# A change to a kernel

A Trainium2 kernel in Tile. Each change is traced through the code before it is run; then its result is given, and at the end why.

## The inputs

From the reference program:

~~~python
D_MODEL = 1024
BATCH = 1
SEQ = 512
DEPTH = 1
D_POOL = D_MODEL
POOL_GROUPS = 4
POOL_GROUP_DIM = D_POOL // POOL_GROUPS
POOL_WINDOWS = (2, 4, 8, 16)
D_MLSTM = D_MODEL
MLSTM_HEADS = 4
HEAD_DIM = D_MLSTM // MLSTM_HEADS
N_DIRS = 2
CONV_WIDTH = 5
CHUNK = 128
N_BRANCHES = 2
EPS = 1e-6
NEG_INIT = -1e30
SPLIT_SIZES = (D_POOL, D_POOL, D_MLSTM, D_MLSTM, D_MLSTM, D_MLSTM, D_MLSTM,
               2 * N_DIRS * MLSTM_HEADS, D_MODEL, D_MODEL)
D_IN = 2 * D_POOL + 5 * D_MLSTM + 2 * N_DIRS * MLSTM_HEADS + N_BRANCHES * D_MODEL
DEPTH_2 = 2
HEAD_DIM_2 = 64
A_Q_HEADS = 6
A_KV_HEADS = 2
WINDOW = 128
B_HEADS = 6
MOBA_BLOCK = 256
MOBA_TOPK = 3
MOBA_Q_CHUNK = 64
C_HEADS = 12
FOX_Q_BLOCK = 128
MEM_HEADS = 4
MEM_LEN = 256
EVEN_MIX = (A_Q_HEADS + B_HEADS + MEM_HEADS) * HEAD_DIM_2
ODD_MIX = (C_HEADS + MEM_HEADS) * HEAD_DIM_2
EVEN_IN = sum(EVEN_SPLIT)
ODD_IN = sum(ODD_SPLIT)
N_ALIBI = A_Q_HEADS + B_HEADS
NEG = -1e30
SCALE = HEAD_DIM_2 ** -0.5
def setup_inputs(seed=0):
    out = dict(first_inputs(seed))
    for name, value in second_inputs(seed + 1).items():
        if name != "x":
            out[name + "_2"] = value
    return out
def setup_inputs(seed=0):
    import zlib
    import numpy as np
    out = dict(_drawn_inputs(seed))
    spreads = {}
    factors = {'conv_qk_b': 8.0,
     'b_igate': 8.0,
     'e_norm_2': 8.0,
     'e_qk_norm_2': 8.0,
     'e_sinks_2': 5.937,
     'e_mem_norm_2': 8.0,
     'o_norm_2': 8.0,
     'o_qk_norm_2': 8.0,
     'o_mem_norm_2': 8.0}
    for name, (base, spread) in spreads.items():
        noise = np.random.default_rng([zlib.crc32(name.encode()), seed]).standard_normal(out[name].shape)
        drawn = base * np.exp(spread * noise) if base else spread * noise
        out[name] = __import__('jax').numpy.asarray(drawn.astype(out[name].dtype))
    for name, factor in factors.items():
        out[name] = (out[name] * factor).astype(out[name].dtype)
    return out
~~~

## The kernel

This version passes the check below. Parts that the changes do not touch are left out, as marked.

~~~python
from collections import deque
from contextlib import ExitStack
import concourse.bass as bass
import concourse.tile as tile
from concourse import mybir
F32 = mybir.dt.float32
F32R = mybir.dt.float32r
BF16 = mybir.dt.bfloat16
I32 = mybir.dt.int32
AF = mybir.ActivationFunctionType
OP = mybir.AluOpType
AX = mybir.AxisListType
T = 512
NT = 4
DM = 1024
KD = 8
WMAX = 272
EPS = 1e-6
BIG = 1e30
POOL_WINDOWS = (2, 4, 8, 16)
LO, HI = slice(0, 64), slice(64, 128)
def bcast_rows(ap, offset, dims):
    return bass.AP(tensor=ap.tensor, offset=ap.offset + offset, ap=[[0, 128]] + dims)
def blk(j):
    return slice(j * 128, j * 128 + 128)
def pack(sizes):
    where, used = {}, []
    for k, n in sorted(sizes.items(), key=lambda e: -e[1]):
        b = next((b for b, u in enumerate(used) if u + n <= 512), None)
        if b is None:
            b = len(used)
            used.append(0)
        where[k] = (b, used[b])
        used[b] += n
    return where, used
class Net:
    def __init__(self, tc, a, out, stop=None):
        self.tc, self.nc, self.a, self.out, self.stop = tc, tc.nc, a, out, stop
        self.active, self.waiting = [], deque()
        self.splits = iter(())
    def weight_list(self):
        a = self.a
        L = []
        def add(label, *pieces):
            L.append((label, pieces))
        w = a["w_in"][0]
        col = lambda m, c, n=256: m[:, c:c + n]
# ... lines 48 to 72 left out
        def mem(m):
            add("mk", col(m, 0))
            add("mv", col(m, 256))
# ... lines 76 to 92 left out
        self.w32 = {}
        self.dma_i = self.w_i = 0
        self.split_i = -1
    def w_dma(self):
        if self.dma_i == len(self.halves):
            return
        i, h = self.halves[self.dma_i]
        self.dma_i += 1
        t = self.wp.tile([128, 4, WMAX], F32, name="w32", bufs=3)
        c = 0
        for ap in self.wlist[i][1]:
            n = ap.shape[1]
            self.nc.sync.dma_start(t[:, :, c:c + n], ap[h * 512:(h + 1) * 512].rearrange("(k p) c -> p k c", p=128))
            c += n
        self.w32[i, h] = t
    def w_split(self, i, pool=(0, 0, 0, 0)):
# ... lines 109 to 111 left out
        wh = self.wp.tile([128, KD, WMAX], F32R, name="wh", bufs=2)
        wl = self.wp.tile([128, KD, WMAX], F32R, name="wl", bufs=2)
        self.wt = wh, wl
        for h in range(pieces[0].shape[0] // 512):
# ... lines 116 to 118 left out
            for q in range(2):
                src = t[:, 2 * q:2 * q + 2, :n]
                s = slice(4 * h + 2 * q, 4 * h + 2 * q + 2)
                nc.scalar.copy(wh[:, s, :n], src)
                (nc.gpsimd if pool[2 * h + q] else nc.vector).tensor_sub(wl[:, s, :n], src, wh[:, s, :n].bitcast(F32))
                if q:
                    self.w_dma()
                yield
    def w(self, label):
        i = self.w_i
        assert self.wlist[i][0] == label, (self.wlist[i][0], label)
        if self.split_i != i:
            self.splits = self.w_split(i)
        for _ in self.splits:
            pass
        r = self.wt
        self.w_i = i + 1
        if i + 1 < len(self.wlist):
            self.split_i = i + 1
            self.splits = self.w_split(i + 1)
        return r
    def tick(self):
        next(self.splits, None)
        if self.waiting and len(self.active) < 3 and (not self.active or self.active[-1][1] >= 4):
            self.active.append([self.waiting.popleft(), 0])
        for ch in list(self.active):
            ch[1] += 1
            try:
                next(ch[0])
            except StopIteration:
                self.active.remove(ch)
    def drain(self):
        while self.active or self.waiting:
            self.tick()
    def chain(self, g):
        self.waiting.append(g)
    def psum(self, tag):
        tag, bufs = ("mm", 3) if tag == "mm" else ("att", 5)
        return self.pp.tile([128, 512], F32, name=tag, tag=tag, bufs=bufs)
    def units_ct(self, w, x, nk=KD, k0=0):
        wh, wl = w
        xh, xl = x
        mm = self.nc.tensor.matmul
        for c in range(2):
            ps = self.psum("mm")
            for k in range(nk):
                if k == nk // 2:
                    self.tick()
                a, b = wh[:, k0 + k, blk(c)], wl[:, k0 + k, blk(c)]
                mm(ps, a, xh[:, k, :], start=(k == 0), stop=False)
                mm(ps, a, xl[:, k, :], start=False, stop=False)
                mm(ps, b, xh[:, k, :], start=False, stop=(k == nk - 1))
            yield c, ps
            self.tick()
    def mm_tc(self, ps, w, x, t, n=256, order=range(KD), first=True, last=True):
        wh, wl = w
        xh, xl = x
        mm = self.nc.tensor.matmul
        for i, k in enumerate(order):
            end = last and i == len(order) - 1
            mm(ps, xh[:, k, blk(t)], wh[:, k, :n], start=(first and i == 0), stop=False, skip_group_check=True)
            mm(ps, xh[:, k, blk(t)], wl[:, k, :n], start=False, stop=False, skip_group_check=True)
            mm(ps, xl[:, k, blk(t)], wh[:, k, :n], start=False, stop=end, skip_group_check=True)
    def units_tc(self, w, x, nt=NT, order=range(KD), before={}, tag="mm"):
        for tp in range(nt // 2):
            ps = self.psum(tag).rearrange("p (a b) -> p a b", a=2)
            for tt in range(2):
                t = 2 * tp + tt
                if t in before:
                    before[t]()
                self.mm_tc(ps[:, tt, :], w, x, t, order=order)
                if not tt:
                    self.tick()
            yield tp, ps
            self.tick()
    def units_t(self, w, x, n=256, order=range(KD), before={}):
        for t in range(NT):
            if t in before:
                before[t]()
            ps = self.psum("att")[:, :n]
            self.mm_tc(ps, w, x, t, n=n, order=order)
            yield t, ps
            self.tick()
    def split(self, h, l, src):
        self.nc.scalar.copy(h, src)
        self.nc.vector.tensor_sub(l, src, h.bitcast(F32))
    def rstd(self, pool, ss, n, cols, name):
        r = pool.tile([128, cols], F32, name=name, bufs=3)
        g = self.nc.gpsimd
        g.tensor_scalar(r, ss, 1.0 / n, EPS, op0=OP.mult, op1=OP.add)
        g.tensor_tensor(r, r, self.mhalf[:, :cols], op=OP.pow)
        return r
    def load_g(self, pool, ap, bufs=1):
        g = pool.tile([128, DM], F32, name="gb", bufs=bufs)
        self.nc.sync.dma_start(g, bcast_rows(ap, 0, [[1, DM]]))
        return g
    def norm_a(self, pool, src, gb):
        nc = self.nc
        ss = pool.tile([128, 1], F32, name="ss", bufs=2)
        self.sumsq(pool, src, ss)
        r = self.rstd(pool, ss, DM, 1, "xr")
        xn = pool.tile([128, DM], F32, name="xn", bufs=2)
        nc.vector.scalar_tensor_tensor(xn, src, r, gb, op0=OP.mult, op1=OP.mult)
        return xn
    def norm_b(self, xn, x, t):
        nc = self.nc
        xh, xl = x
        for hf in range(2):
            ps = self.psum("tp").rearrange("p (a b) -> p a b", a=4)
            for k in range(4):
                nc.tensor.transpose(ps[:, k, :], xn[:, blk(4 * hf + k)], self.ident)
            d = (slice(None), slice(4 * hf, 4 * hf + 4), blk(t))
            self.split(xh[d], xl[d], ps)
    def sumsq(self, pool, src, acc):
        junk = pool.tile([128, 1024], F32, name="junk", bufs=1)
        self.nc.scalar.activation(junk[:, :src.shape[-1]], src, AF.Square, accum_out=acc)
    def consts(self):
        nc, cp = self.nc, self.cp
        self.ident = ident = cp.tile([128, 128], F32, name="ident")
# ... lines 238 to 242 left out
        self.mhalf = cp.tile([128, 8], F32, name="mhalf")
        nc.vector.memset(self.mhalf, -0.5)
        self.ones = cp.tile([1, 128], F32, name="ones")
        nc.vector.memset(self.ones, 1.0)
        self.identb = cp.tile([128, 128], BF16, name="identb")
        nc.vector.tensor_copy(self.identb, ident)
        self.maskb = cp.tile([128, 128], BF16, name="maskb")
# ... lines 250 to 252 left out
    def param_cols(self, rp):
        nc, a, cp = self.nc, self.a, self.cp
        r1 = rp.tile([128, 128], F32, name="r1")
# ... lines 256 to 260 left out
        r2 = rp.tile([16, 128], F32, name="r2")
        nc.vector.memset(r2, 0.0)
        for hf in range(2):
            nc.sync.dma_start(r2[0:6, hf * 64:hf * 64 + 64], a["e_qk_norm_2"].rearrange("o n d -> (o n) d"))
            nc.sync.dma_start(r2[6:10, hf * 64:hf * 64 + 64], a["o_qk_norm_2"].rearrange("o n d -> (o n) d"))
        yield
        ps = self.psum("tp")
        nc.tensor.transpose(ps[:, 0:128], r1, self.ident)
        nc.tensor.transpose(ps[:, 128:144], r2, self.ident[:16, :16])
        c1 = cp.tile([128, 144], F32, name="c1")
        nc.vector.tensor_copy(c1, ps[:, :144])
        c2 = cp.tile([128, 48], F32, name="c2")
# ... lines 273 to 283 left out
    def layer1(self):
        tc, nc, a = self.tc, self.nc, self.a
        right, st = ExitStack(), ExitStack()
        pool = lambda s, name, **kw: s.enter_context(tc.tile_pool(name=name, bufs=1, reuse_waits="tile", **kw))
        big = lambda p, n: (p.tile([128, KD, T], F32R, name=n + "h"), p.tile([128, KD, T], F32R, name=n + "l"))
        x = big(pool(right, "x1T", side="right"), "x")
        with tc.tile_pool(name="zz", bufs=1, reuse_waits="tile") as zp:
            hp = pool(st, "heads")
            self.vt = (hp.tile([128, NT, 258], F32R, name="vh"), hp.tile([128, NT, 258], F32R, name="vl"))
# ... lines 293 to 295 left out
            self.qpad = [hp.tile([128, T + 4], F32, name=f"qpad{c}") for c in range(2)]
# ... lines 297 to 299 left out
            with tc.tile_pool(name="pre", bufs=1, reuse_waits="tile", side="right") as pre, tc.manual_schedule():
# ... lines 301 to 309 left out
            with tc.tile_pool(name="pool", bufs=1, reuse_waits="tile") as pl:
# ... lines 311 to 315 left out
        for c in range(4):
# ... lines 317 to 319 left out
            for e in range(2):
                t = m2[:, e, :]
                nc.vector.tensor_add(t, t, self.m1[:, e, :])
                h, l = self.mg[0][:, 2 * c + e, :], self.mg[1][:, 2 * c + e, :]
                nc.scalar.activation(h, t, AF.Copy, scale=0.5)
                nc.vector.scalar_tensor_tensor(l, t, 0.5, h.bitcast(F32), op0=OP.mult, op1=OP.subtract)
        right.close()
    def start1(self, pre, hp, x):
        nc, a = self.nc, self.a
        xt = [pre.tile([128, DM], F32, name=f"xt{t}") for t in range(NT)]
        load = lambda t: nc.sync.dma_start(xt[t], a["x"][0, blk(t), :])
        grow = pre.tile([1, DM], F32, name="grow")
# ... lines 332 to 341 left out
        gc = hp.tile([128, NT, 128], F32, name="gcol")
        nc.gpsimd.memset(gc, 0.0)
        self.gwide = [hp.tile([128, 640], F32, name=n, tag=n)[:, :T] for n in ("pH0", "pH1", "pH2", "pH3", "pL0")]
        nc.gpsimd.memset(self.gwide[1][0:64], 1.0)
        nc.gpsimd.memset(self.gwide[3], 0.0)
        nc.gpsimd.memset(self.gwide[4], 0.0)
        gps = [self.psum("tp") for _ in range(2)]
        for hf in range(2):
            nc.tensor.matmul(gps[hf], self.ones, grow[:, 512 * hf:512 * hf + 512], start=True, stop=True)
        ss = pre.tile([128, NT, 2], F32, name="ss")
        junk = pre.tile([128, DM], F32, name="junk")
        half = lambda hf: slice(512 * hf, 512 * hf + 512)
        xn, pt, ps = {}, {}, {}
        def square(t):
            if t == 0:
                nc.scalar.activation(junk[:, half(0)], xt[t][:, half(0)], AF.Square, accum_out=ss[:, t, 0:1])
                nc.vector.tensor_tensor_reduce(out=junk[:, half(1)], in0=xt[t][:, half(1)], in1=xt[t][:, half(1)],
                                               op0=OP.mult, op1=OP.add, scale=1.0, scalar=0.0,
                                               accum_out=ss[:, t, 1:2])
                nc.gpsimd.tensor_tensor(ss[:, t, 0:1], ss[:, t, 0:1], ss[:, t, 1:2], op=OP.add)
            else:
                nc.scalar.activation(junk, xt[t], AF.Square, accum_out=ss[:, t, 0:1])
        def norm(t):
            r = self.rstd(pre, ss[:, t, 0:1], DM, 1, "xr")
            xn[t] = pre.tile([128, DM], F32, name="xn", bufs=2)
            for hf in range(2):
                nc.vector.scalar_tensor_tensor(xn[t][:, half(hf)], xt[t][:, half(hf)], r, gps[hf],
                                               op0=OP.mult, op1=OP.mult)
        def turn(t):
            for hf in range(2):
                pt[t, hf] = self.psum("tp").rearrange("p (a b) -> p a b", a=4)
                for k in range(4):
                    nc.tensor.transpose(pt[t, hf][:, k, :], xn[t][:, blk(4 * hf + k)], self.ident)
        def xsplit(t, hf):
            d = (slice(None), slice(4 * hf, 4 * hf + 4), blk(t))
            self.split(x[0][d], x[1][d], pt[t, hf])
        def mm(t, k0, k1):
            if not k0:
                ps[t] = self.psum("mm")[:, :272]
            self.mm_tc(ps[t], w, x, t, n=272, order=range(k0, k1), first=not k0, last=k1 == KD)
        def evac(t):
            p = ps[t]
            self.split(self.vt[0][:, t, :256], self.vt[1][:, t, :256], p[:, :256])
            nc.vector.tensor_copy(gc[:, t, :].rearrange("p (k d h) -> p k d h", k=2, d=2)[:, :, :, 0:4],
                                  p[:, 256:272].rearrange("p (d k h) -> p k d h", d=2, k=2))
        square(0)
        norm(0)
        turn(0)
        self.split_i, self.splits = 0, self.w_split(0, (0, 0, 0, 1))
        next(self.splits)
        square(1)
        xsplit(0, 0)
        next(self.splits)
        xsplit(0, 1)
        w = self.wt
        norm(1)
        mm(0, 0, 4)
        turn(1)
        next(self.splits)
        next(self.splits)
        assert self.w("v0") is w
        mm(0, 4, 8)
        square(2)
        for hf in range(2):
            xsplit(1, hf)
        norm(2)
        for t in range(1, NT):
            mm(t, 0, 2)
            evac(t - 1)
            self.tick()
            if t + 1 < NT:
# ... lines 413 to 425 left out
    def gates(self, hp, gc):
        nc, a = self.nc, self.a
        gbias = hp.tile([128, 1], F32, name="gbias")
# ... lines 429 to 433 left out
        ps = self.psum("tp")
# ... lines 435 to 455 left out
        for _ in range(8):
            yield
        ps = self.psum("tp").rearrange("p (a b c) -> p a b c", a=2, b=4)
# ... lines 459 to 461 left out
        cc = hp.tile([128, 2, 4, 64], F32, name="ccol")
# ... lines 463 to 465 left out
    def conv_silu(self, hp, ps, ch, dst, c):
        nc = self.nc
        qp = self.qpad[c]
        nc.scalar.copy(qp[:, 2:T + 2], ps)
        acc = hp.tile([128, T], F32, name="acc", bufs=2)
        nc.scalar.activation(acc, ps, AF.Identity, scale=self.conv_w(2, ch), bias=self.conv_b(ch))
        for j in (0, 1, 3, 4):
            nc.vector.scalar_tensor_tensor(acc, qp[:, j:j + T], self.conv_w(j, ch), acc, op0=OP.mult, op1=OP.add)
        th = qp[:, 2:T + 2]
        nc.scalar.activation(th, acc, AF.Tanh, scale=0.5)
        nc.vector.scalar_tensor_tensor(acc, th, 1.0, acc, op0=OP.add, op1=OP.mult)
        self.split(dst[0][:, c, :], dst[1][:, c, :], acc)
    def head_units(self, hp, h, x, yb):
        nc = self.nc
        pair = lambda n: (hp.tile([128, 2, T], F32R, name=n + "h"), hp.tile([128, 2, T], F32R, name=n + "l"))
        q, k = pair("q"), pair("k")
        for c, ps in self.units_ct(self.w(f"q{h}"), x):
            self.conv_silu(hp, ps, 2 * h + c, q, c)
        G = hp.tile([128, NT, 256], F32, name="G", bufs=2)
        for tp, ps in self.units_tc(self.w(f"o{h}"), x):
            nc.scalar.activation(G[:, 2 * tp:2 * tp + 2, :], ps, AF.Tanh, scale=0.5)
        for c, ps in self.units_ct(self.w(f"k{h}"), x):
            self.conv_silu(hp, ps, 8 + 2 * h + c, k, c)
        for tp, ps in self.units_tc(self.w(f"z{h}"), x):
            s = slice(2 * tp, 2 * tp + 2)
            tz = hp.tile([128, 2, 256], F32, name="tz", bufs=1)
            nc.scalar.activation(tz, ps, AF.Tanh, scale=0.5)
            nc.vector.scalar_tensor_tensor(tz, tz, 1.0, ps, op0=OP.add, op1=OP.mult)
            nc.vector.scalar_tensor_tensor(G[:, s, :], G[:, s, :], 1.0, tz, op0=OP.add, op1=OP.mult)
# ... lines 495 to 499 left out
    def mlstm(self, hp, h, q, k, G, yb):
        nc = self.nc
        mm = nc.tensor.matmul
        vh, vl = self.vt
        mb = hp.tile([128, 2, T], F32, name="mb", bufs=1)
        nc.sync.dma_start(mb, bcast_rows(self.mscr, h * T, [[32 * T, 2], [1, T]]))
        pH, pL = [], []
        for i in range(NT):
            ps = self.psum("att")
            for kt in range(2):
                mm(ps, k[0][:, kt, blk(i)], q[0][:, kt, :], start=(kt == 0), stop=False)
                mm(ps, k[0][:, kt, blk(i)], q[1][:, kt, :], start=False, stop=False)
                mm(ps, k[1][:, kt, blk(i)], q[0][:, kt, :], start=False, stop=(kt == 1))
            nf, nb = T - 128 * i, 128 * (i + 1)
            dd = hp.tile([128, 640], F32, name="dd", bufs=2)
            nc.scalar.activation(dd[:, :nf], mb[:, 0, 128 * i:], AF.Exp, scale=-1.0, bias=self.ccol(i, 0, h))
            nc.scalar.activation(dd[:, nf:], mb[:, 1, :nb], AF.Exp, scale=-1.0, bias=self.ccol(i, 1, h))
            nc.gpsimd.affine_select(out=dd[:, 0:128], in_=dd[:, 0:128], pattern=[[1, 128]], compare_op=OP.is_ge,
                                    fill=0.0, base=0, channel_multiplier=-1)
# ... lines 519 to 522 left out
            h_ = hp.tile([128, 640], F32R, name=f"pH{i}")
            l_ = hp.tile([128, 640], F32R, name=f"pL{i}")
            self.split(h_, l_, dd)
            pH.append(h_)
            pL.append(l_)
            yield
        yield
        hbs = {}
        for j in range(NT):
            po = []
            for d in range(2):
                p = self.psum("att")
                ii = range(j + 1) if d == 0 else range(j, NT)
                for i in ii:
                    c = 128 * (j - i) if d == 0 else T - 128 * i + 128 * j
                    cs = slice(c, c + 128)
                    mm(p[:, :258], pH[i][:, cs], vh[:, i, :], start=(i == ii[0]), stop=False)
                    mm(p[:, :258], pH[i][:, cs], vl[:, i, :], start=False, stop=False)
                    mm(p[:, :258], pL[i][:, cs], vh[:, i, :], start=False, stop=(i == ii[-1]))
                po.append(p)
            with self.tc.high_priority(offset=150):
                dn = hp.tile([128, 2], F32, name="dn", bufs=2)
# ... lines 545 to 549 left out
                hb = hp.tile([128, 256], F32, name="hb", bufs=4)
                hbs[j] = hb
                nc.scalar.activation(hb, po[0][:, :256], AF.Copy, scale=dn[:, 0:1])
                nc.vector.scalar_tensor_tensor(hb, po[1][:, :256], dn[:, 1:2], hb, op0=OP.mult, op1=OP.add)
                ss = hp.tile([128, 1], F32, name="hss", bufs=2)
                sq = hp.tile([128, 256], F32, name="hsq", bufs=1)
                nc.scalar.activation(sq, hb, AF.Square, accum_out=ss)
                r = self.rstd(hp, ss, 256, 1, "hr")
                nc.vector.scalar_tensor_tensor(hb, hb, r, G[:, j, :], op0=OP.mult, op1=OP.mult)
            yield
        if h < 3:
            yield
            yield
        pt = [self.psum("tp") for _ in range(2)]
        for j in range(NT):
            for c in range(2):
                nc.tensor.transpose(pt[c][:, blk(j)], hbs[j][:, blk(c)], self.ident)
            if j % 2:
                yield
        for c in range(2):
            ct = 2 * h + c
            nc.scalar.activation(yb[0][:, ct, :], pt[c], AF.Copy, scale=self.mlstm_g(ct))
            nc.vector.scalar_tensor_tensor(yb[1][:, ct, :], pt[c], self.mlstm_g(ct), yb[0][:, ct, :].bitcast(F32),
                                           op0=OP.mult, op1=OP.subtract)
    def za_units(self, zp, g, x):
        nc = self.nc
        zz = zp.tile([128, 2, T], F32, name="zz", bufs=2)
        for c, ps in self.units_ct(self.w(f"za{g}"), x):
            nc.scalar.activation(zz[:, c, :], ps, AF.Tanh, scale=0.5)
            nc.vector.scalar_tensor_tensor(zz[:, c, :], zz[:, c, :], 1.0, ps, op0=OP.add, op1=OP.mult)
        return zz
    def u_units(self, pl, g, x):
        nc = self.nc
        w = POOL_WINDOWS[g]
        r = (pl.tile([128, 2, T], F32R, name="plh", bufs=2), pl.tile([128, 2, T], F32R, name="pll", bufs=2))
        for c, ps in self.units_ct(self.w(f"u{g}"), x):
            u = pl.tile([128, 544], F32, name="u", bufs=2)
# ... lines 587 to 589 left out
            s = pl.tile([128, 544], F32, name="s1", bufs=2)
            nc.vector.tensor_add(s[:, 1:544], u[:, 0:543], u[:, 1:544])
            lo, hi, step = 1, 544, 1
            while 2 * step < w:
                n = pl.tile([128, 544], F32, name="s2", bufs=2)
# ... lines 595 to 602 left out
    def mix_units(self, w, g, pooled, zz, ya):
        nc = self.nc
        for c, ps in self.units_ct(w, pooled, nk=2, k0=2 * (g % 2)):
            z, ct = zz[:, c, :], 2 * g + c
            nc.vector.scalar_tensor_tensor(z, ps, self.pool_s(ct), z, op0=OP.mult, op1=OP.mult)
            self.split(ya[0][:, ct, :], ya[1][:, ct, :], z)
    def pool_path(self, pl, zp, mp, zz, x, ya, yb):
        nc = self.nc
        self.edge = edge = pl.tile([128, 4, 16], F32, name="edge")
# ... lines 612 to 623 left out
        for g in (2, 3):
            zz.append(self.za_units(zp, g, x))
            p.append(self.u_units(pl, g, x))
        self.m1 = self.proj_units(th, 1, 0, yb)
        w = self.w("m23")
        for g in (2, 3):
            self.mix_units(w, g, p[g - 2], zz[g - 2], ya)
    def gate_units(self, mp, br, c, x):
        th = mp.tile([128, 2, T], F32, name="mth", bufs=2)
        for e, ps in self.units_ct(self.w(f"g{'ab'[br]}{c}"), x):
            self.nc.scalar.activation(th[:, e, :], ps, AF.Tanh, scale=0.5, bias=self.merge_b(br, 2 * c + e))
        return th
    def proj_units(self, th, br, c, y):
        for e, ps in self.units_ct(self.w(f"p{'ab'[br]}{c}"), y):
            self.nc.vector.scalar_tensor_tensor(th[:, e, :], th[:, e, :], 1.0, ps, op0=OP.add, op1=OP.mult)
        return th
    def merge_half(self, mp, br, c, x, y):
        return self.proj_units(self.gate_units(mp, br, c, x), br, c, y)
    def out1(self, pool, scr):
        nc, a = self.nc, self.a
        gb = self.load_g(pool, a["norm_post_g"], bufs=3)
        X = [pool.tile([128, DM], F32, name=f"X{t}") for t in range(NT)]
        ssp = pool.tile([128, NT, 4], F32, name="ssp")
        def evac(c, t, ps):
            cs = slice(256 * c, 256 * c + 256)
            nc.vector.tensor_mul(X[t][:, cs], ps, gb[:, cs])
            self.sumsq(pool, ps, ssp[:, t, c:c + 1])
        self.out_start(self.mg, (0, 1, 2, 3, 4, 5))
        self.out_units(evac, self.mg, (6, 7))
        self.gb = self.load_g(pool, a["e_norm_2"], bufs=3)
        self.xn = {}
        for t, ps in self.units_t(self.w("out3"), self.mg):
            evac(3, t, ps)
            ss = pool.tile([128, 1], F32, name="oss", bufs=2)
            nc.vector.reduce_sum(ss, ssp[:, t, :], axis=AX.X)
            r = self.rstd(pool, ss, DM, 1, "or")
            xr = pool.tile([128, DM], F32, name="xres", bufs=2)
# ... lines 661 to 666 left out
    def mem_prep(self, pool, g):
        nc = self.nc
        self.memT = m = (pool.tile([128, KD, 256], F32R, name="memh"), pool.tile([128, KD, 256], F32R, name="meml"))
        gb = self.load_g(pool, g, bufs=3)
        def load(t):
            mt = pool.tile([128, DM], F32, name="memx", bufs=1)
            nc.sync.dma_start(mt, self.a["mem_2"][0, blk(t), :])
            return mt
        mt = load(0)
        for t in range(2):
            for _ in range(2 if t else 5):
                yield
            xn = self.norm_a(pool, mt, gb)
            if not t:
                mt = load(1)
            for _ in range(3):
                yield
            self.norm_b(xn, m, t)
    def boundary(self, pool, X, x):
# ... lines 686 to 688 left out
        for _, ps in self.units_tc(w, m, nt=2):
            self.mem_kn = self.head_norm(ps)
        def turn(t):
            self.norm_b(self.xn.pop(t), x, t)
            if t + 2 < NT:
                self.xn[t + 2] = self.norm_a(pool, X[t + 2], self.gb)
        w = self.w("mv")
        for _, ps in self.units_tc(w, m, nt=2, before={1: lambda: turn(0)}):
            self.mem_v = self.memp.tile([128, 2, 256], F32, name="memv")
# ... lines 698 to 700 left out
    def head_norm(self, ps):
        na, w = ps.shape[1:]
        qn = self.hn.tile([128, 2, w], F32, name=f"qn{w}", bufs=4)
        self.head_norm_to(qn[:, :na, :], ps)
        return qn
    def head_norm_to(self, qn, ps):
# ... lines 707 to 710 left out
        sq = pool.tile([128, 2, 256], F32, name="sq", bufs=1)
        nc.scalar.activation(sq[:, :na, :w], ps, AF.Square)
        ss = pool.tile([128, 8], F32, name="qss", bufs=2)
        heads = lambda t: t.rearrange("p a (h d) -> p a h d", d=64)
        nc.vector.reduce_sum(ss[:, :n].rearrange("p (a h) -> p a h", a=na), heads(sq[:, :na, :w]), axis=AX.X)
        r = self.rstd(pool, ss[:, :n], 64, n, f"qr{n}")
        nc.vector.tensor_tensor(heads(qn), heads(ps),
                                r.rearrange("p (a h) -> p a h", a=na)[:, :, :, None].to_broadcast([128, na, nh, 64]),
                                op=OP.mult)
    def q_stack(self, pool, pt, g, rows=(LO, HI)):
        nc = self.nc
        r = []
        for e, src in enumerate((LO, HI)):
            hi = rows[e]
            lo = HI if hi == LO else LO
            q = pool.tile([128, T], F32R, name="qe" if e == 0 else "qo", bufs=2)
            nc.scalar.activation(q[hi], pt[src], AF.Copy, scale=g[src])
            nc.vector.scalar_tensor_tensor(q[lo], pt[src], g[src], q[hi].bitcast(F32), op0=OP.mult, op1=OP.subtract)
            r.append(q)
        return r
    def k_stack(self, pool, pt, g, nm, n=T, bufs=1):
        nc = self.nc
        ke = pool.tile([128, n], F32R, name=f"ke{nm}", bufs=bufs)
        ko = pool.tile([128, n], F32R, name=f"ko{nm}", bufs=bufs)
        kl = pool.tile([128, n], F32R, name=f"kl{nm}", bufs=bufs)
        nc.scalar.activation(ke[LO], pt[LO], AF.Copy, scale=g[LO])
        nc.scalar.activation(ko[HI], pt[HI], AF.Copy, scale=g[HI])
        nc.vector.scalar_tensor_tensor(kl[LO], pt[LO], g[LO], ke[LO].bitcast(F32), op0=OP.mult, op1=OP.subtract)
        nc.vector.scalar_tensor_tensor(kl[HI], pt[HI], g[HI], ko[HI].bitcast(F32), op0=OP.mult, op1=OP.subtract)
        nc.vector.tensor_copy(ke[HI], ke[LO].bitcast(F32))
        nc.vector.tensor_copy(ko[LO], ko[HI].bitcast(F32))
        return ke, ko, kl
    def pair_t(self, qn, c0, nt=NT):
        pt = self.psum("tp")
        for t in range(nt):
            self.nc.tensor.transpose(pt[:, blk(t)], qn[t // 2][:, t % 2, c0:c0 + 128], self.ident)
        return pt[:, :nt * 128]
    def attend(self, pool, prep, done, span, v, bias=None, sink=None, fox=False):
        nc = self.nc
        mm = nc.tensor.matmul
        yield
        qk = prep()
        yield
        yield
        spans = [span(j) for j in range(NT)]
        width = {j: s1 - s0 for j, (s0, s1) in enumerate(spans)}
        bank, used = pack(width)
        off = {j: sum(width[i] for i in range(j)) for j in range(NT)}
        tot = sum(width.values())
        ni = max(s1 for _, s1 in spans) // 128
        js = {i: [j for j in range(NT) if spans[j][0] <= i * 128 < spans[j][1]] for i in range(ni)}
        tbank, tused = pack({i: 128 * len(js[i]) for i in js})
        tbase = [sum(tused[:b]) for b in range(len(tused))]
        P = {}
        for hh in range(2):
            q, k, kl, rows = qk[hh]
            ps = [self.psum("att") for _ in used]
            view = {j: ps[bank[j][0]][:, bank[j][1]:bank[j][1] + width[j]] for j in range(NT)}
            for j in sorted(range(NT), key=lambda j: bank[j]):
                mm(view[j], q[:, blk(j)], k[:, slice(*spans[j])], start=(bank[j][1] == 0), stop=False,
                   skip_group_check=True)
            if fox:
                for j in range(NT):
                    mm(view[j][:, width[j] - 128:], self.identb, self.maskb, start=False, stop=False,
                       skip_group_check=True)
            for j in range(NT):
                mm(view[j], q[rows, blk(j)], kl[rows, slice(*spans[j])], start=False, stop=True,
                   skip_group_check=True)
            mn = pool.tile([128, NT], F32, name="mn", bufs=3)
            rs = pool.tile([128, NT], F32, name="rs", bufs=3)
            p = pool.tile([128, 1280], F32, name="p", bufs=3)
            pj = lambda j: p[:, off[j]:off[j] + width[j]]
            if bias is None:
                for b in range(len(used)):
                    j0 = [j for j in range(NT) if bank[j][0] == b]
                    nc.vector.tensor_reduce(mn[:, j0[0]:j0[-1] + 1],
                                            ps[b][:, :used[b]].rearrange("p (a b) -> p a b", a=len(j0)),
                                            axis=AX.X, op=OP.min)
            else:
                bf = bias(hh)
            for j in range(NT):
                src = view[j]
                if bias is not None:
                    nc.vector.tensor_tensor_reduce(out=pj(j), in0=src, in1=bf(j), op0=OP.add, op1=OP.min,
                                                   scale=1.0, scalar=3e38 if sink is None else sink[hh][0],
                                                   accum_out=mn[:, j:j + 1])
                    src = pj(j)
                nc.scalar.activation(pj(j), src, AF.Exp, scale=-1.0, bias=mn[:, j:j + 1], accum_out=rs[:, j:j + 1])
            if sink is not None:
                es = pool.tile([128, NT], F32, name="es", bufs=2)
# ... lines 801 to 805 left out
            P[hh] = p
            yield
        yield
        PT = {}
        for hh in range(2):
            p = P[hh]
            pt = pool.tile([128, 1280], F32, name="PT", bufs=2)
            for b in range(len(tused)):
                ps = self.psum("tp")
                for i in js:
                    if tbank[i][0] == b:
                        for n, j in enumerate(js[i]):
                            c = off[j] + i * 128 - spans[j][0]
                            o = tbank[i][1] + 128 * n
                            nc.tensor.transpose(ps[:, o:o + 128], p[:, c:c + 128], self.ident)
                dst, src = pt[:, tbase[b]:tbase[b] + tused[b]], ps[:, :tused[b]]
                if b % 2:
                    nc.vector.tensor_copy(dst, src)
                else:
                    nc.scalar.copy(dst, src)
            PT[hh] = pt
            yield
        yield
        out = self.psum("att")
        for i in js:
            c = slice(js[i][0] * 128, js[i][-1] * 128 + 128)
            o = tbase[tbank[i][0]] + tbank[i][1]
            for hh in range(2):
                mm(out[64 * hh:64 * hh + 64, c], v(hh, i), PT[hh][:, o:o + 128 * len(js[i])],
                   start=(i == 0), stop=(i == ni - 1), skip_group_check=True)
        done(out)
    def z_units(self, label, x):
        nc = self.nc
        for e, ps in self.units_ct(self.w(label), x):
            z = self.yp.tile([128, T], F32, name="zs", bufs=6)
            nc.scalar.activation(z, ps, AF.Tanh, scale=0.5)
            nc.vector.scalar_tensor_tensor(z, z, 1.0, ps, op0=OP.add, op1=OP.mult)
            yield e, z
    def gate_y(self, out, z, i):
        self.nc.vector.scalar_tensor_tensor(z, out, 0.5, z, op0=OP.mult, op1=OP.mult)
        self.split(self.y[0][:, i, :], self.y[1][:, i, :], z)
    def result(self, i):
        def done(out):
            if i in self.Z:
                self.gate_y(out, self.Z.pop(i), i)
            else:
                r = self.yp.tile([128, T], F32, name="zs", bufs=6)
                self.nc.scalar.copy(r, out)
                self.R[i] = r
        return done
    def gates_z(self, label, i, x):
        for e, z in self.z_units(label, x):
            if i + e in self.R:
                self.gate_y(self.R.pop(i + e), z, i + e)
            else:
                self.Z[i + e] = z
    def mem_pair(self, pool, p, cm, kg, qg):
        def prep():
            k = self.k_stack(self.memp, self.pair_t([self.mem_kn], 128 * p, nt=2), self.gain(kg), f"m{p}", 256)
            q = self.q_stack(pool, self.pair_t(cm, 128 * p), self.qgain(qg))
            return [(q[hh], k[hh], k[2], (LO, HI)[hh]) for hh in range(2)]
        return self.attend(pool, prep, self.result(6 + p), lambda j: (0, 256),
                           lambda hh, i: self.mem_v[:, i, (2 * p + hh) * 64:(2 * p + hh) * 64 + 64])
    def qk_units(self, label, x):
        return [self.head_norm(ps) for _, ps in self.units_tc(self.w(label), x)]
    def layer2(self, pool, x, cm):
        nc, a = self.nc, self.a
        slope = [2.0 ** (-8.0 * (h + 1) / 12) for h in range(12)]
        base = pool.tile([128, T], F32, name="base")
        bi = pool.tile([128, 1280], I32, name="p", bufs=3)[:, :T]
# ... lines 876 to 879 left out
        bw = pool.tile([128, 256], F32, name="bw")
        nc.gpsimd.affine_select(out=bw, in_=base[:, 256:512], pattern=[[1, 256]], compare_op=OP.is_gt, fill=BIG,
                                base=0, channel_multiplier=-1)
        sk = pool.tile([128, 2, 6], F32, name="sk")
        nc.sync.dma_start(sk[:, 1, :], bcast_rows(a["e_sinks_2"], 0, [[1, 6]]))
        nc.vector.tensor_scalar_mul(sk[:, 0, :], sk[:, 1, :], -1.0)
        def table(h):
            t = pool.tile([128, T], F32, name="tab", bufs=1)
            if h < 6:
                nc.vector.tensor_scalar_mul(t[:, 256:512], bw, slope[h])
                return lambda j: t[:, 384:512] if j == 0 else t[:, 256:512]
            nc.vector.tensor_scalar_mul(t, base, slope[h])
            return lambda j: t[:, 384 - 128 * j:512]
        vt = lambda: pool.tile([128, NT, 128], F32, name="av", bufs=3)
# ... lines 894 to 898 left out
        for tp, ps in self.units_tc(self.w("c2"), x):
            nc.scalar.copy(av[:, 2 * tp:2 * tp + 2, :], ps[:, :, 0:128])
            bq.append(self.head_norm(ps[:, :, 128:256]))
        kv = []
        def swa(p):
            def prep():
                if p == 0:
                    kv.extend(self.k_stack(pool, self.pair_t(c1, 128), self.gain(1), "b", bufs=2))
                kvh = [(2 * p + hh) // 3 for hh in range(2)]
                rows = [(LO, HI)[n] for n in kvh]
                q = self.q_stack(pool, self.pair_t(*((c0, 128 * p) if p < 2 else (c1, 0))), self.qgain(0), rows)
                return [(q[hh], kv[kvh[hh]], kv[2], rows[hh]) for hh in range(2)]
            sink = [(sk[:, 0, h:h + 1], sk[:, 1, h:h + 1]) for h in (2 * p, 2 * p + 1)]
            return self.attend(pool, prep, self.result(p), lambda j: (max(0, j - 1) * 128, j * 128 + 128),
                               lambda hh, i: av[:, i, (2 * p + hh) // 3 * 64:(2 * p + hh) // 3 * 64 + 64],
                               bias=lambda hh: table(2 * p + hh), sink=sink)
        def moba(p, qc, kc, bv):
            def prep():
                q = self.q_stack(pool, self.pair_t(*qc), self.qgain(2))
                k = self.k_stack(pool, self.pair_t(*kc), self.gain(3), "b", bufs=2)
                return [(q[hh], k[hh], k[2], (LO, HI)[hh]) for hh in range(2)]
            return self.attend(pool, prep, self.result(3 + p), lambda j: (0, j * 128 + 128),
                               lambda hh, i: bv[:, i, hh * 64:hh * 64 + 64], bias=lambda hh: table(6 + 2 * p + hh))
        for p in range(3):
            self.chain(swa(p))
        self.gates_z("z0", 0, x)
        self.gates_z("z1", 2, x)
        c4 = self.qk_units("c4", x)
        bv, c5 = [vt()], []
        for tp, ps in self.units_tc(self.w("c5"), x):
            nc.scalar.copy(bv[0][:, 2 * tp:2 * tp + 2, :], ps[:, :, 128:256])
            c5.append(self.head_norm(ps[:, :, 0:128]))
        self.chain(moba(0, (bq, 0), (c4, 0), bv[0]))
        c3 = self.qk_units("c3", x)
        bv += [vt(), vt()]
        for tp, ps in self.units_tc(self.w("c6"), x):
            for p in range(2):
                nc.scalar.copy(bv[1 + p][:, 2 * tp:2 * tp + 2, :], ps[:, :, blk(p)])
        self.chain(moba(1, (c3, 0), (c4, 128), bv[1]))
        self.chain(moba(2, (c3, 128), (c5, 0), bv[2]))
        self.gates_z("zm", 6, x)
        self.gates_z("z2", 4, x)
        self.out_start(self.y, (0, 1, 2, 3, 6, 7))
        self.drain()
    def fox_gates(self, pool, cfc):
        nc, a = self.nc, self.a
        fb = pool.tile([128, 1], F32, name="fb")
        nc.sync.dma_start(fb[0:12, :], a["o_b_f_2"][0].rearrange("(h o) -> h o", o=1))
        yield
        yield
        ps = self.psum("tp")
        for t in range(NT):
            nc.tensor.transpose(ps[0:12, blk(t)], cfc[:, t, :], self.ident)
        w = pool.tile([128, 1280], F32, name="p", bufs=3)
        f, e = w[0:12, 0:512], w[0:12, 512:1024]
        cs = pool.tile([128, 1280], F32, name="p", bufs=3)[0:12, :512]
        nc.vector.tensor_scalar_add(f, ps[0:12], fb[0:12])
        nc.vector.scalar_tensor_tensor(e, f, -1.0, f, op0=OP.mult, op1=OP.max)
        nc.scalar.activation(e, e, AF.Exp, scale=-1.0)
        nc.scalar.activation(e, e, AF.Ln, bias=1.0)
        nc.vector.scalar_tensor_tensor(f, f, 0.0, e, op0=OP.min, op1=OP.subtract)
        nc.gpsimd.memset(e, 1.0)
        nc.vector.tensor_tensor_scan(cs, e, f, 0.0, op0=OP.mult, op1=OP.add)
        self.cscr = self.tc.dram_tile([12, T], F32, name="cscr")
        nc.sync.dma_start(self.cscr, cs)
    def layer3(self, pool, x, cm, cfc):
        nc, a = self.nc, self.a
# ... lines 966 to 969 left out
        def cv(c):
            ts = [pool.tile([128, NT, 128], F32, name="cv", bufs=3) for _ in range(2)]
            for tp, ps in self.units_tc(self.w(f"cv{c}"), x):
                for e in range(2):
                    nc.scalar.copy(ts[e][:, 2 * tp:2 * tp + 2, :], ps[:, :, blk(e)])
            cvs[2 * c], cvs[2 * c + 1] = ts
        def fox(p):
            c = self.qk_units(f"qk{p}", x)
            cb = pool.tile([128, 2, T], F32, name="cb", bufs=2)
            nc.sync.dma_start(cb, bcast_rows(self.cscr, 2 * p * T, [[T, 2], [1, T]]))
            def prep():
                q = self.q_stack(pool, self.pair_t(c, 0), self.qgain(6))
                k = self.k_stack(pool, self.pair_t(c, 128), self.gain(7), "c", bufs=2)
                return [(q[hh], k[hh], k[2], (LO, HI)[hh]) for hh in range(2)]
            self.chain(self.attend(pool, prep, self.result(p), lambda j: (0, j * 128 + 128),
                                   lambda hh, i: cvs[p][:, i, hh * 64:hh * 64 + 64],
                                   bias=lambda hh: (lambda j: cb[:, hh, 0:128 * j + 128]), fox=True))
        cv(0), fox(0)
        self.gates_z("z0", 0, x)
        fox(1), cv(1), fox(2)
        self.gates_z("z1", 2, x)
        fox(3), cv(2), fox(4), fox(5)
        self.gates_z("zm", 6, x)
        self.gates_z("z2", 4, x)
        self.out_start(self.y, (0, 1, 2, 3, 6, 7))
        self.drain()
    def out_res(self, X, scr_in, dst, after=None):
        nc = self.nc
        for t in range(NT):
            nc.sync.dma_start(X[t], scr_in[blk(t), :])
        def evac(c, t, ps):
            cs = slice(256 * c, 256 * c + 256)
            nc.vector.tensor_add(X[t][:, cs], X[t][:, cs], ps)
            nc.sync.dma_start(dst[blk(t), cs], X[t][:, cs])
        self.out_units(evac, self.y, (4, 5))
        for t, ps in self.units_t(self.w("out3"), self.y):
            evac(3, t, ps)
            if after:
                after(t)
    def out_start(self, y, order):
        w = self.w("out0")
        ps = [self.psum("att").rearrange("p (a b) -> p a b", a=2) for _ in range(2)]
        for t in range(NT):
            self.mm_tc(ps[t // 2][:, t % 2, :], w, y, t, order=order, first=(t % 2 == 0), last=False)
            self.tick()
        self.out0 = w, ps
    def out_units(self, evac, y, order):
        w, ps = self.out0
        for tp in range(2):
            for tt in range(2):
                self.mm_tc(ps[tp][:, tt, :], w, y, 2 * tp + tt, order=order, first=False)
            self.tick()
            for tt in range(2):
                evac(0, 2 * tp + tt, ps[tp][:, tt, :])
        for c in range(1, 3):
            for tp, ps in self.units_tc(self.w(f"out{c}"), y):
                for tt in range(2):
                    evac(c, 2 * tp + tt, ps[:, tt, :])
    def build(self):
        with ExitStack() as top:
            self.top = top
            top.enter_context(self.tc.manual_schedule(engines={mybir.EngineType.PE}))
            self.body()
    def body(self):
        tc, nc, a = self.tc, self.nc, self.a
        pool = lambda name, **kw: self.top.enter_context(tc.tile_pool(name=name, bufs=1, reuse_waits="tile", **kw))
        scope = lambda name: tc.tile_pool(name=name, bufs=1, reuse_waits="tile")
        self.cp = pool("const")
        self.wp = pool("w")
        self.pp = pool("ps", space=bass.MemoryType.PSUM)
        self.weight_list()
        self.consts()
        self.layer1()
        scr = [tc.dram_tile([T, DM], F32, name=f"xscr{i}") for i in range(2)]
        xp = pool("xT", side="right")
        xT = lambda: (xp.tile([128, KD, T], F32R, name="xh"), xp.tile([128, KD, T], F32R, name="xl"))
        with scope("out1") as pl:
            self.chain(self.mem_prep(pl, a["e_mem_norm_2"]))
            X = self.out1(pl, scr[0])
            self.drain()
            if self.stop == 1:
                self.dump(X)
            else:
                x = xT()
                turns = self.boundary(pl, X, x)
# ... lines 1055 to 1060 left out
        yt = lambda: (self.yp.tile([128, KD, T], F32R, name="yh"), self.yp.tile([128, KD, T], F32R, name="yl"))
# ... lines 1062 to 1065 left out
        with scope("out2") as pl:
            self.chain(self.mem_prep(pl, a["o_mem_norm_2"]))
            X = [pl.tile([128, DM], F32, name=f"X{t}") for t in range(NT)]
            self.xn, self.gb = {}, self.load_g(pl, a["o_norm_2"], bufs=3)
            def after(t):
                if t < 2:
                    self.xn[t] = self.norm_a(pl, X[t], self.gb)
# ... lines 1073 to 1079 left out
            cfc = self.hn.tile([128, NT, 12], F32, name="cfc")
            cm = []
            for t, ps in self.units_t(w, x, n=268, before=turns):
                nc.vector.tensor_copy(cfc[:, t, :], ps[:, 0:12])
                if t % 2 == 0:
                    cm.append(self.hn.tile([128, 2, 256], F32, name="qn256", bufs=4))
                self.head_norm_to(cm[-1][:, t % 2:t % 2 + 1, :], ps[:, None, 12:268])
        self.y = yt()
        with scope("att3") as pl:
            self.layer3(pl, x, cm, cfc)
        with scope("out3") as pl:
            self.out_res([pl.tile([128, DM], F32, name=f"X{t}") for t in range(NT)], scr[1], self.out[0])
    def dump(self, X):
        for t in range(NT):
            self.nc.sync.dma_start(self.out[0, blk(t), :], X[t])
_INS = ["x", "norm_pre_g", "w_in", "conv_qk_w", "conv_qk_b", "b_igate", "b_fgate", "pool_mix_w", "pool_scale",
# ... lines 1096 to 1098 left out
def kernel(**inputs):
    import numpy as np
    import concourse.bacc as bacc
    from concourse.bass_utils import run_bass_kernel_spmd
    nc = bacc.Bacc("TRN2", target_bir_lowering=False, num_devices=1)
    arrays, aps = {}, {}
    for name in _INS:
        arr = np.ascontiguousarray(inputs[name])
        arrays[f"in_{name}_dram"] = arr
        aps[name] = nc.dram_tensor(f"in_{name}_dram", arr.shape, mybir.dt.from_np(arr.dtype), kind="ExternalInput").ap()
    out = nc.dram_tensor("out_0_dram", (1, T, DM), F32, kind="ExternalOutput").ap()
# ... lines 1110 to 1114 left out
~~~

## The check

Each version is built for the chip and then run in the instruction-level simulator with its race detector on. The run must end, and the outputs must be finite and agree with the reference within bounds. A version can fail by a data race, a semaphore race, a deadlock, NaN or inf, wrong values, a read of memory that it has not written, or a refusal by the build. The simulator fills memory that was never written with NaN and refuses most reads of bytes that still belong to an earlier tile. Tile gives a tile its slot at its first write; tiles of one tag take their slots in the order in which the code first writes them, while other ready work may be reordered; a deadlock over slots is found when the kernel is built. The race detector takes semaphore waits and drains, with what follows from them, as order. Queue order serves between TensorE's matmuls and transposes, except in the row-tile case below; on another engine it does not order a compute instruction's write after an earlier compute instruction's read, whatever the distance. It also counts as data races, when nothing orders them, two engines on one PSUM bank and 32-partition quadrant, reads included; two matmuls from different row tiles of one tiling mode into one bank and quadrant; and two Pool instructions in which different Q7 cores both read or both write the same 16 partitions, the cores being counted from each operand's start partition. A wait on an engine's compute instruction covers its earlier compute instructions. Most reads of SBUF or PSUM bytes last written under another tensor's name are refused, padding included.

## Change 1, to the kernel above

~~~diff
--- before.py
+++ after.py
@@ -153,7 +153,7 @@
     def chain(self, g):
         self.waiting.append(g)
     def psum(self, tag):
-        tag, bufs = ("mm", 3) if tag == "mm" else ("att", 5)
+        tag, bufs = ("all", 8)
         return self.pp.tile([128, 512], F32, name=tag, tag=tag, bufs=bufs)
     def units_ct(self, w, x, nk=KD, k0=0):
         wh, wl = w
@@ -737,8 +737,8 @@
         nc.scalar.activation(ko[HI], pt[HI], AF.Copy, scale=g[HI])
         nc.vector.scalar_tensor_tensor(kl[LO], pt[LO], g[LO], ke[LO].bitcast(F32), op0=OP.mult, op1=OP.subtract)
         nc.vector.scalar_tensor_tensor(kl[HI], pt[HI], g[HI], ko[HI].bitcast(F32), op0=OP.mult, op1=OP.subtract)
-        nc.vector.tensor_copy(ke[HI], ke[LO].bitcast(F32))
-        nc.vector.tensor_copy(ko[LO], ko[HI].bitcast(F32))
+        nc.scalar.activation(ke[HI], pt[LO], AF.Copy, scale=g[LO])
+        nc.scalar.activation(ko[LO], pt[HI], AF.Copy, scale=g[HI])
         return ke, ko, kl
     def pair_t(self, qn, c0, nt=NT):
         pt = self.psum("tp")
@@ -750,6 +750,7 @@
         mm = nc.tensor.matmul
         yield
         qk = prep()
+        yield
         yield
         yield
         spans = [span(j) for j in range(NT)]
@@ -938,7 +939,7 @@
         self.chain(moba(2, (c3, 128), (c5, 0), bv[2]))
         self.gates_z("zm", 6, x)
         self.gates_z("z2", 4, x)
-        self.out_start(self.y, (0, 1, 2, 3, 6, 7))
+        self.out_start(self.y, (0, 1, 2, 3, 6, 7), more=True)
         self.drain()
     def fox_gates(self, pool, cfc):
         nc, a = self.nc, self.a
@@ -1006,22 +1007,42 @@
             evac(3, t, ps)
             if after:
                 after(t)
-    def out_start(self, y, order):
+    def out_start(self, y, order, more=False):
+        pair = lambda: self.psum("att").rearrange("p (a b) -> p a b", a=2)
         w = self.w("out0")
-        ps = [self.psum("att").rearrange("p (a b) -> p a b", a=2) for _ in range(2)]
-        for t in range(NT):
-            self.mm_tc(ps[t // 2][:, t % 2, :], w, y, t, order=order, first=(t % 2 == 0), last=False)
+        self.out0 = [(w, pair(), tp) for tp in range(2)]
+        self.held = None
+        for i in range(3 if more else 2):
+            if i == 2:
+                self.out0.append((self.w("out1"), pair(), 0))
+                self.held, self.splits = self.splits, iter(())
+            w, ps, tp = self.out0[i]
+            for tt in range(2):
+                self.mm_tc(ps[:, tt, :], w, y, 2 * tp + tt, order=order, first=(tt == 0), last=False)
+                self.tick()
+    def out_units(self, evac, y, order):
+        def rest(w, ps, tp):
+            for tt in range(2):
+                self.mm_tc(ps[:, tt, :], w, y, 2 * tp + tt, order=order, first=False)
             self.tick()
-        self.out0 = w, ps
-    def out_units(self, evac, y, order):
-        w, ps = self.out0
-        for tp in range(2):
+        for i in range(2):
+            w, ps, tp = self.out0[i]
+            rest(w, ps, tp)
             for tt in range(2):
-                self.mm_tc(ps[tp][:, tt, :], w, y, 2 * tp + tt, order=order, first=False)
-            self.tick()
+                evac(0, 2 * tp + tt, ps[:, tt, :])
+        if self.held:
+            self.splits = self.held
+            w, ps, _ = self.out0[2]
+            rest(w, ps, 0)
             for tt in range(2):
-                evac(0, 2 * tp + tt, ps[tp][:, tt, :])
-        for c in range(1, 3):
+                evac(1, tt, ps[:, tt, :])
+            ps = self.psum("mm").rearrange("p (a b) -> p a b", a=2)
+            for tt in range(2):
+                self.mm_tc(ps[:, tt, :], w, y, 2 + tt)
+                self.tick()
+            for tt in range(2):
+                evac(1, 2 + tt, ps[:, tt, :])
+        for c in range(2 if self.held else 1, 3):
             for tp, ps in self.units_tc(self.w(f"out{c}"), y):
                 for tt in range(2):
                     evac(c, 2 * tp + tt, ps[:, tt, :])
~~~

### Trace

1. Hunks in order.
 - `psum`: one tag "all", 8 buffers, replaces "mm" 3 and "att" 5; all eight PSUM banks.
 - `k_stack`: `ke[HI]` and `ko[LO]` now come from `pt` on ScalarE.
 - `attend`: one more `yield` after `prep()`.
 - `layer2`: `out_start(..., more=True)`.
 - `out_start`/`out_units`: a third held bank (out1, t=0,1), a parked generator `self.held`, and a new tick pattern.

2. PSUM tag. A [128, 512] F32 tile is 2 KiB, one bank, and 3+5 was already 8. Could the merged tag starve PE? PE is in manual order. At any point the old tags left at most 3 "mm" and 5 "att" tiles unreleased, so a merged request that follows the same order finds a slot. Strict rotation is not in play, because out0's two held tiles outlived many later "att" tiles. With three held, a fox or moba score takes 3 banks (512, 384+128, 256): 6 of 8, plus one tile for projections. It fits.

3. `k_stack`. Is ScalarE output on other partitions than its input legal here? `q_stack` writes `q[hi]` from `pt[src]` with differing halves when both rows are LO. Input and `scale=g[LO]` share partitions 0-63. The value is the same function of the same input as `ke[LO]`, so it is identical. ScalarE may read PSUM. Closed.

4. Extra `yield`. An attend now takes 11 calls: prep at call 2, scores at 5 and 6, PT at 8 and 9, out at 11. Starts remain 4 ticks apart, since the first chain ends at 11 before the fourth starts at 13. Is y block 3 written before `out_start` reads it? After swa is chained, z0, z1, c4, c5, c3, c6, zm, z2 give 4 ticks each, 32 in all. moba0 starts at 17, or 21 if both mem pairs queue ahead, and ends by 31. Blocks 4 and 5 are not in `order`. In layer3, fox3 is chained at tick 32 and ends at 43, before 52. That holds.

5. Tags used by chains. "p" (3): A's PT at 8 and 9 precedes B's second score at 10. "qe" (2): A's last read at call 5 precedes C's prep at call 10. "av"/"cv" reuse waits one tick longer, with at most two projection banks stuck and spare PSUM for PE to reach the freeing `out` matmuls. No cycle there.

6. Held weights. `wh`/`wl` have two slots: out0 and out1. `self.held, self.splits = self.splits, iter(())` parks out2's split before its first write; it resumes after both out0 tiles finish. Labels run out0, out1, out2, out3; `range(2 ...)` skips out1. With `more=False`, `held` is None, giving the old path.

7. Accumulation. First matmul at tt=0 starts the bank, tt=1 has start False and finds clear bits, so it overwrites; `rest` uses `first=False`. In the second out1 tile both tt start, which clears bits and not data, as the Trainium skill's PSUM page states; tt=0's group is then complete. Sound.

8. Ticks in `out_units` after layer2. `mem_prep` is chained on pool `pl` before `out_res`, and layer2 ended in `drain()`. Old count before `units_t`: out0 2, out1 4, out2 4 = 10. New count: out0 2, `rest` for out1 1, two for the second out1 tile, out2 4 = 9. One tick is lost. What rides on ticks?

9. `mem_prep` by call. Five yields; call 6 runs `norm_a` for t=0. Three yields; call 9 runs `norm_b`. Two yields; call 11 runs `norm_a` for t=1. Call 14 runs its `norm_b`. `norm_a` takes `pool.tile([128, DM], F32, name="xn", bufs=2)` from the same `pl` that `after(t)` uses: `self.xn[t] = self.norm_a(pl, X[t], self.gb)` for t=0,1.

10. Order of "xn" tiles, old. `units_t` yields t=0, `evac` and `after(0)` run, then tick 11: memory t=1. Then `after(1)`. Order: mem0, xn[0], mem1, xn[1]. xn[1] waits for mem1's transposes at call 14, which need nothing later, so it resolves.

11. Order, new. t=0: `after(0)`, tick 10 (only a yield). t=1: `after(1)`, then tick 11: memory t=1. Order: mem0, xn[0], xn[1], mem1. mem0 is released at call 9, so xn[0] and xn[1] fill both slots. mem1's first write needs one of them released.

12. Who releases them? xn[0] is read by `norm_b(self.xn.pop(t), x, t)` in `turn(0)`, which boundary runs from `before={1: lambda: turn(0)}` in the "mv" loop, after the mk projection over `m`. mem1's `norm_b` transposes are traced earlier: call 14 comes at tick 14, in a drain, or at the latest at the mk loop's tick between tt=0 and tt=1 (13 ticks pass in `out_res`). PE is manually ordered, so its transposes of mem1 stand before those of xn[0] and xn[1]. mem1 waits on an xn slot, the slot waits on PE transposes of xn[0], and PE waits on mem1. That closes a cycle.

13. Could hidden lines undo it? Lines 1073-1079 (the `out_res` call) and 686-688 are left out. A drain there leaves call 14 ahead of `turn(0)`; the printed `after`, `boundary` and `mem_prep` decide the order. Out1's copy keeps 10 ticks there, since `more` is False.

14. Forecast: arithmetic, PSUM and weight slots stand up. The lost tick swaps mem1 and xn[1] in a two-slot tag, and the cycle over "xn" slots should be found while the kernel is built: a deadlock.

Verdict before the run: it deadlocks (chance of passing: 6 in 100).

### Result

The version deadlocked.

~~~text
DeadlockException: Deadlock detected!
Tile xn_8798 (needed by I-8799, InstTensorScalarPtr from kernel.py::221) is waiting for a slot of tag 'xn' (without tag= or offset=, a tile's tag is its name) of pool 'out2' (bufs=2); all of that tag's slots are held by xn_8747, xn_8786.
Tile wh_8973 (needed by I-8975, InstTensorCopy from kernel.py::122) is waiting for a slot of tag 'wh' (without tag= or offset=, a tile's tag is its name) of pool 'w' (bufs=2); all of that tag's slots are held by wh_8749, wh_8901.
Tile w32_9027 (needed by I-9028, InstDMACopy from kernel.py::105) is waiting for a slot of tag 'w32' (without tag= or offset=, a tile's tag is its name) of pool 'w' (bufs=3); all of that tag's slots are held by w32_8858, w32_8940, w32_8946.
If the tiles on a line above must be live at the same time, raise bufs= for their tag or give some of them another tag.
  line 1131, in kernel: with tile.TileContext(nc) as tc:
~~~

## Trying a fix

Steps 8 to 12 found it. `xn_8798`, written at line 221 in `norm_a`, is the second memory tile; `xn_8747` and `xn_8786` are `xn[0]` and `xn[1]`, holding both 'xn' slots of 'out2'. The 'wh' and 'w32' waits follow. The repair restores the tenth tick.

~~~diff
--- before.py
+++ after.py
@@ -1037,4 +1037,5 @@
             for tt in range(2):
                 evac(1, tt, ps[:, tt, :])
+            self.tick()
             ps = self.psum("mm").rearrange("p (a b) -> p a b", a=2)
             for tt in range(2):
~~~

The held path now gives 2 + 2 + 2 + 4 = 10 ticks, so tick 11 writes the second memory tile after `xn[0]` and before `xn[1]`, and call 14 transposes it before `turn(0)`. No slot or byte is added; the resumed split of out2 only advances one step sooner. What remains is a fault hidden in layer 3, where the merged PSUM tag and the later attend calls have not been shown to pass. Chance of passing: 88 in 100.

The patched version passed the check.

The pass confirms that ten ticks clear the "xn" cycle, and that no second fault hid behind it in layer 3 under this check; the patched version was not run on a chip. It cures the fault with one `self.tick()` and adds no wait of its own. It gives up no part of the change: the merged PSUM tag, the third held bank and the ScalarE copies stay. None of these hunks was tested alone.

## Why change 1 failed

The rule that decides the case is the slot rule given with the check: tiles of one tag are first written in the order in which the code writes them, and a later one waits for a slot. Before the change, `out_units` made ten ticks, so tick 11 fell between `after(0)` and `after(1)`. `after(1)` then waited only for transposes that stand earlier in the manual PE order than those of `turn`.

On a chip. The build stops while the instructions are being ordered, so no program exists and nothing reaches a chip.

The trace in hindsight. Steps 8 to 12 decided it, and they hold: the tick count fell from ten to nine, the second `norm_a` is call 11, and its `norm_b`, call 14, falls after the 13 ticks of `out_res`.

Step 12 rested partly on the left-out start of `boundary`, and step 13 named that and the `out_res` call; the message bears the order out. Step 4 left the place of the memory pairs in the queue open and tried both. The patched version keeps the merged PSUM tag, the parked split, the extra `yield` and the ScalarE copies and passes, so under this check what steps 2, 3, 4, 6 and 7 conclude stands.

To carry over. When a change adds or removes `tick()` calls around generators that share a small tag with the main path, recount the tick at which each generator first writes that tag. Then compare the new order of first writes with the manual PE order of the reads that free the slots.
